# A change to a kernel

A Trainium2 kernel in raw Bass. Each change is traced through the code before it is run; then its result is given, and at the end why.

## The inputs

From the reference program:

~~~python
D_MODEL = 1024
BATCH = 1
SEQ = 256
DEPTH = 1
HEAD_DIM = 64
N_NSA_HEADS = 8
N_NSA_KV = 2
NSA_REP = N_NSA_HEADS // N_NSA_KV
N_FOX_HEADS = 4
N_SB_HEADS = 4
D_NSA = N_NSA_HEADS * HEAD_DIM
D_FOX = N_FOX_HEADS * HEAD_DIM
D_SB = N_SB_HEADS * HEAD_DIM
D_MIX = D_NSA + D_FOX + D_SB
N_NSA_BRANCH = 3
CMP_LEN = 32
CMP_STRIDE = 16
CMP_HIDDEN = 128
SEL_LEN = 64
SEL_TOPK = 16
WINDOW = 512
Q_BLOCK = 128
N_EXPERTS = 32
TOP_K = 4
D_EXPERT = D_MODEL
SWIGLU_LIMIT = 7.0
SWIGLU_ALPHA = 1.702
MOE_BLOCK = 256
DEEPNORM_ALPHA = (2 * DEPTH) ** 0.25
DEEPNORM_BETA = (8 * DEPTH) ** -0.25
LN_EPS = 1e-5
RMS_EPS = 1e-6
NEG_INF = -1e30
FORGET_BIAS_INIT = 3.0
COL_NSA_Q = D_NSA
COL_NSA_KV = N_NSA_BRANCH * 2 * N_NSA_KV * HEAD_DIM
COL_NSA_GATE = N_NSA_BRANCH * N_NSA_HEADS
COL_FOX_QKV = 3 * D_FOX
COL_FOX_F = N_FOX_HEADS
COL_SB_QKV = 3 * D_SB
OFF_NSA_KV = COL_NSA_Q
OFF_NSA_GATE = OFF_NSA_KV + COL_NSA_KV
OFF_FOX_QKV = OFF_NSA_GATE + COL_NSA_GATE
F32 = jnp.float32
~~~

The reference program's inputs, by name, type and shape:

~~~text
x: float32 [1, 256, 1024]
w_in: float32 [1, 1024, 2844]
b_in: float32 [1, 2844]
cmp_pos_k: float32 [1, 32, 64]
cmp_pos_v: float32 [1, 32, 64]
cmp_w1_k: float32 [1, 2048, 128]
cmp_w2_k: float32 [1, 128, 64]
cmp_w1_v: float32 [1, 2048, 128]
cmp_w2_v: float32 [1, 128, 64]
g_out: float32 [1, 1024]
w_out: float32 [1, 1024, 1024]
ln1_g: float32 [1, 1024]
ln1_b: float32 [1, 1024]
router_w: float32 [1, 1024, 32]
router_b: float32 [1, 32]
w_gate_up: float32 [1, 32, 1024, 2048]
b_gate_up: float32 [1, 32, 2048]
w_down: float32 [1, 32, 1024, 1024]
b_down: float32 [1, 32, 1024]
ln2_g: float32 [1, 1024]
ln2_b: float32 [1, 1024]
~~~

## The kernel

This version passes the check below. Parts that the changes do not touch are left out, as marked.

~~~python
from contextlib import ExitStack
import concourse.bass as bass
from concourse import mybir
ALU = mybir.AluOpType
ACT = mybir.ActivationFunctionType
AX = mybir.AxisListType
F32 = mybir.dt.float32
BF16 = mybir.dt.bfloat16
U32 = mybir.dt.uint32
I32 = mybir.dt.int32
P = 128
TOKENS = 256
TB = TOKENS // P
D = 1024
KT = D // P
DH = 64
CMP_LEN, CMP_STRIDE, CMP_BLOCKS = 32, 16, 16
N_EXPERTS = 32
TOP_K = 4
PAIRS = N_EXPERTS // 2
IN_ORDER = 3
SLOTS = 64
XSLOTS = 32
MAX_EXTRA = (TOKENS - SLOTS) // XSLOTS
EXPERTS_PADDED = N_EXPERTS + 2
GU_CHUNKS = 4
DN_CHUNKS = 4
assert KT == 2 * GU_CHUNKS == 2 * DN_CHUNKS
ALPHA = 2.0 ** 0.25
SCALE = DH ** -0.5
LN_EPS, RMS_EPS = 1e-5, 1e-6
LIMIT, SWIGLU_ALPHA = 7.0, 1.702
MASKED = -1e30
NOT_ROUTED = -4096.0
N_ROWS, G_OUT_COL = 57, 49
GELU_C = 0.7978845608028654
C_Q, C_KC, C_VC, C_KS, C_VS, C_KW, C_VW, C_GATE = 0, 512, 640, 768, 896, 1024, 1152, 1280
C_FQ, C_FK, C_FV, C_FF, C_BQ, C_BK, C_BV, D_IN = 1304, 1560, 1816, 2072, 2076, 2332, 2588, 2844
V_SEL, V_WIN, V_GATE, V_FOX, V_F, V_SB, V_COLS = 0, 128, 256, 280, 536, 540, 796
W_IN_GROUPS = [(C_KC, C_KS), (C_KS, C_FQ), (0, C_KC), (C_FQ, C_FV), (C_FV, C_BQ), (C_BQ, C_BV), (C_BV, D_IN)]
def slope(head):
    return 2.0 ** (-8.0 * (head + 1) / 8)
def hybrid_layer(nc, x, w_in, b_in, pos_k, pos_v, w1_k, w2_k, w1_v, w2_v, g_out, w_out, ln1_g, ln1_b,
                 router_w, router_b, w_gu, b_gu, w_dn, b_dn, ln2_g, ln2_b, out):
    with ExitStack() as ctx:
        def sb(name, cols, dt=F32):
            return ctx.enter_context(nc.sbuf_tensor(name, [P, cols], dt))
        def sem(name):
            return ctx.enter_context(nc.semaphore(name))
        GU = KT * 2 * D
        WB = sb("WB", 2 * GU + KT * D)
        reg_b, reg_a, reg_dn = WB[:, 0:GU], WB[:, GU:2 * GU], WB[:, 2 * GU:2 * GU + KT * D]
        gu_slot = [reg_a.rearrange("p (k n) -> p k n", k=KT), reg_b.rearrange("p (k n) -> p k n", k=KT)]
        dn_slot = reg_dn.rearrange("p (k n) -> p k n", k=KT)
        def dn_rows(e, k, n, last=False):
            if e == 1 and k < 2:
                return dn_odd[:, k:k + n, :]
            return (dn_last if last else dn_slot)[:, k:k + n, :]
# ... lines 59 to 67 left out
        def w_cols(grp, k, c, n):
            a = W_IN_GROUPS[grp][0]
            return w_in_g[grp][:, k, c - a:c - a + n]
        wo_sb = dn_slot
        def carver(region):
            at = [0]
            def take(cols, **shape):
                a = region[:, at[0]:at[0] + cols]
                at[0] += cols
                if shape:
                    names = " ".join(shape)
                    a = a.rearrange(f"p ({names}) -> p {names}", **shape)
                return a
            return take
        X = sb("X", TB * D)
# ... lines 83 to 86 left out
        bgu = S1[:, KT * TOKENS:KT * TOKENS + 512]
        S2 = sb("S2", 6400)
# ... lines 89 to 114 left out
        CT = take(TB * P, b=TB, t=P)
        oh = take(TB * P, b=TB, s=P)
        sel = take(2 * SLOTS, e=2, s=SLOTS)
# ... lines 118 to 122 left out
        K = sb("K", 1142)
# ... lines 124 to 126 left out
        pidx = take(4)
# ... lines 128 to 141 left out
        ecnt = take(2)
        row1 = take(16)
        before = take(2 * P)
# ... lines 145 to 149 left out
        QUARTER = GU // GU_CHUNKS
# ... lines 151 to 163 left out
        V = take(TB * V_COLS, b=TB, c=V_COLS)
# ... lines 165 to 168 left out
        L = [take(768) for _ in range(3)]
        PT = [take(768) for _ in range(2)]
# ... lines 171 to 176 left out
        VCZ = take(512, h=8, d=DH)
# ... lines 178 to 197 left out
        def first_keys(a):
            return a.rearrange("p (h c) -> p h c", h=2)[:, :, 0:256]
        def last_keys(a):
            return a.rearrange("p (h c) -> p h c", h=2)[:, :, 256:384]
# ... lines 202 to 220 left out
        PB = [ctx.enter_context(nc.psum_tensor(f"PB{i}", [P, 512], F32)) for i in range(8)]
# ... lines 222 to 230 left out
        s_gul = [[sem(f"s_gul{e}{c}") for c in range(GU_CHUNKS)] for e in range(2)]
# ... lines 232 to 242 left out
        NL = len(outputs) - 2
# ... lines 244 to 257 left out
        NU = len(units)
        NSA = 8
# ... lines 260 to 266 left out
        def need(eng, what):
            n, v = ready[what]
            eng.wait_ge(s[n], v)
        def chain(eng, name):
            n = [0]
            def link(ins):
                n[0] += 1
                ins.then_inc(s[name], 1)
                eng.wait_ge(s[name], n[0])
            return link
        @block.sync
        def _(sp_):
# ... lines 279 to 281 left out
            for i, (a, b) in enumerate(W_IN_GROUPS):
# ... lines 283 to 286 left out
                if i == 1:
                    for c, n, at, _ in toks.values():
                        sp.dma_start(bV[:, at:at + n], b_in[0:1, c:c + n].broadcast_to([P, n])).then_inc(s["bv_ld"], 16)
            gu_v = w_gu[0].rearrange("e (h p m) n -> e p h m n", p=P, h=2)
            dn_v = w_dn[0].rearrange("e (h p m) n -> e p h m n", p=P, h=2)
            def load_gu(i, par, c):
                kk = KT // GU_CHUNKS
                src = gu_v[2 * i + par] if isinstance(i, int) else gu_v[bass.ds(2 * i + par, 1)].rearrange("e p h m n -> (e p) h m n")
                sp.dma_start(gu_slot[par][:, kk * c:kk * c + kk, :], src[:, c // 2, 2 * (c % 2):2 * (c % 2) + 2, :]).then_inc(s_gul[par][c], 16)
            def load_dn(i, par, c):
                kk = KT // DN_CHUNKS
                src = dn_v[2 * i + par] if isinstance(i, int) else dn_v[bass.ds(2 * i + par, 1)].rearrange("e p h m n -> (e p) h m n")
                sp.dma_start(dn_rows(par, kk * c, kk, isinstance(i, int) and 2 * i + par == N_EXPERTS - 1), src[:, c // 2, 2 * (c % 2):2 * (c % 2) + 2, :]).then_inc(s_dnl[par][c], 16)
            def count_extra_blocks(e):
                n = sp.value_load(nx[0:1, e:e + 1] if isinstance(e, int) else nx[0:1, bass.ds(e, 1)], min_val=0, max_val=MAX_EXTRA)
                sp.reg_add(xcount, xcount, n)
            def use_by_extra_blocks(c):
                return sp.snap(sp.snap(xcount, min_val=0, max_val=96) * 4 + (c + 1), min_val=1, max_val=4 * 97)
# ... lines 305 to 316 left out
            for t, src in ((lng, ln1_g), (lnb, ln1_b)):
                sp.dma_start(t, src[0:1, :].broadcast_to([P, D])).then_inc(s["ln_ld"], 16)
            sp.dma_start(rw.rearrange("p (h m) e -> p h m e", h=2),
                         router_w[0].rearrange("(h p m) e -> p h m e", p=P, h=2)).then_inc(s["ln_ld"], 16)
# ... lines 321 to 336 left out
            load_dn(0, 1, 0)
            def next_gu(i, par, chunks=range(GU_CHUNKS)):
                for c in chunks:
                    xc = use_by_extra_blocks(c)
                    sp.wait_ge(s["guc"], i * (2 * GU_CHUNKS) + (par * GU_CHUNKS + c + 1))
                    sp.wait_ge(s["xguc"], xc)
                    load_gu(i + 1, par, c)
            def next_dn(i, par, chunks=range(1, DN_CHUNKS)):
                for c in chunks:
                    xc = use_by_extra_blocks(c)
                    sp.wait_ge(s["dn_used"], i * (2 * DN_CHUNKS) + (par * DN_CHUNKS + c + 1))
                    sp.wait_ge(s["xdnc"], xc)
                    if c == 0:
                        load_dn(i + 1, par, c)
                    else:
                        load_dn(i + par, 1 - par, c)
# ... lines 353 to 374 left out
            count_extra_blocks(N_EXPERTS - 2)
            sp.wait_ge(s["guc"], (N_EXPERTS - 1) * GU_CHUNKS)
            sp.wait_ge(s["xguc"], use_by_extra_blocks(GU_CHUNKS - 1))
            for c in range(1, DN_CHUNKS):
                load_dn(PAIRS - 1, 1, c)
            for t, src in ((fg, ln2_g), (fb, ln2_b)):
                sp.dma_start(t, src[0:1, :].broadcast_to([P, D])).then_inc(s["ln2_ld"], 16)
            for b in range(TB):
                for h in range(2):
# ... lines 384 to 453 left out
            def reciprocal_deviation(n):
                pool.wait_ge(s["lnstat"], n + 1)
                o = 24 + 4 * (n % 2)
                pool.tensor_tensor(st[:, o + 2:o + 3], st[:, o + 1:o + 2], half[:, 0:1], ALU.pow).then_inc(s["lnp"], 1)
# ... lines 458 to 462 left out
        def _(act):
# ... lines 464 to 478 left out
            for n in range(4):
                act.dma_start(bgu[32 * n:32 * n + N_EXPERTS, :], b_gu[0][:, 512 * n:512 * n + 512]).then_inc(s["bgu_ld"], 16)
            for b in (1, 3):
                act.wait_ge(s["xt_ps"], b + 1)
# ... lines 483 to 486 left out
            def bias_copy(dst, src, name, p0, p1):
                return act.activation(dst, src, ACT.Identity, bias=cols[p0:p1, bcol[name]:bcol[name] + 1])
# ... lines 489 to 513 left out
            def exps(u):
                act.wait_ge(s["ttr"], u + 1)
                l = L[u % 3]
                for c, (a, b) in enumerate(((0, 128), (128, 256), (256, 512), (512, 768))):
                    ins = act.activation(l[:, a:b], l[:, a:b], ACT.Exp, bias=nmx[u % 3][:, c:c + 1],
                                         accum_out=sm[u % 3][:, c:c + 1])
                ins.then_inc(s["exp"], 1)
            def pta(u):
                act.wait_ge(s["pts"], 2 * u + 1)
                if u >= 2:
                    act.wait_ge(s["pv"], u - 1)
                act.activation(PT[u % 2][:, 0:384], PB[4][:, 0:384], ACT.Copy).then_inc(s["pta"], 1)
            def squares(i):
                kind, r = o_order[i]
                last = {"nsa": 2 * r + 2, "fox": 9 + r, "sb": NU + 1 + r}[kind]
                act.wait_ge(s["pv"], last)
                ps = PB[6 + i % 2][:, 0:256]
                g = {"nsa": 0, "fox": 1, "sb": 2}[kind]
                first = r == 0
                if not first:
                    act.wait_ge(s["ssq_acc"], sum(1 for k, rr_ in o_order[:i] if rr_ > 0))
                link(act.activation(ssq[:, g, :] if first else sq, ps, ACT.Square))
                act.activation(oT[:, i, :], ps, ACT.Copy, scale=cols[:, G_OUT_COL + i:G_OUT_COL + i + 1]).then_inc(s["oscaled"], 1)
# ... lines 537 to 590 left out
            def slots_to_sbuf(h, bank, n):
                act.wait_ge(s["ga"], n)
                act.activation(xg[:, 4 * h:4 * h + 4, :].rearrange("p k s -> p (k s)"), PB[bank][:, :], ACT.Copy)\
                   .then_inc(s["xg_ok"], 1)
# ... lines 595 to 598 left out
            def extra_slots():
                act.reg_add(xcount, xcount, 1)
                xc = act.snap(xcount, min_val=1, max_val=96)
                act.wait_ge(s["xga"], xc)
                act.activation(xrows, PB[7][:, 0:256], ACT.Copy).then_inc(s["xgs"], 1)
                act.wait_ge(s["xgt"], xc)
                act.activation(yx[:, 0:KT * XSLOTS], PB[7][:, 256:512], ACT.Copy).then_inc(s["xxg"], 1)
            def extra_sigmoid():
                act.wait_ge(s["xgok"], act.snap(xcount, min_val=1, max_val=96))
                act.activation(act_x[0:64, :], gt[0:64, :], ACT.Gelu_apprx_sigmoid).then_inc(s["xsig"], 1)
            def extra_act_copy():
                xc = act.snap(xcount, min_val=1, max_val=96)
                act.wait_ge(s["xct"], xc)
                act.activation(CTx[:, :, :].rearrange("p b t -> p (b t)"), PB[7][:, 0:256], ACT.Copy)\
                   .then_inc(s["xctd"], 1)
                act.wait_ge(s["xat"], xc)
                act.activation(actTx[:, :, :].rearrange("p c s -> p (c s)"), PB[6][:, 0:256], ACT.Copy)\
                   .then_inc(s["xactT"], 1)
            def extra_outputs():
                act.wait_ge(s["xdnc"], act.snap(act.snap(xcount, min_val=0, max_val=96) * 4 + DN_CHUNKS, min_val=1, max_val=4 * 97))
                act.activation(yx, PB[6][:, :], ACT.Copy).then_inc(s["xyd"], 1)
            def sigmoid(n):
                act.wait_ge(s["g_ok"], n)
                act.activation(act_sb, gt, ACT.Gelu_apprx_sigmoid).then_inc(s["sig"], 1)
            def act_columns(bank, n):
                act.wait_ge(s["at"], n)
                act.activation(actT[:, :, :].rearrange("p c s -> p (c s)"), PB[bank][:, :], ACT.Copy)\
                   .then_inc(s["actT"], 1)
            def combine_weights(n):
                act.wait_ge(s["ct"], n)
                act.wait_ge(s["comb"], n)
                act.activation(CT[:, :, :].rearrange("p b t -> p (b t)"), PB[6][:, 0:256], ACT.Copy)\
                   .then_inc(s["ct_sb"], 1)
            def expert_output(e, n, bank=7):
                act.wait_ge(s["dn_used"], n * DN_CHUNKS)
                act.activation(ysb[64 * e:64 * e + 64, 1, :], PB[bank][64:128, :], ACT.Copy).then_inc(s["ysb_ok"], 1)
            def extra_blocks(t):
                n = act.value_load(nx[0:1, t:t + 1] if isinstance(t, int) else nx[0:1, bass.ds(t, 1)], min_val=0,
                                   max_val=MAX_EXTRA)
                with act.If(n > 0):
                    with act.Fori(0, n):
                        extra_slots()
                        extra_sigmoid()
                        extra_act_copy()
                        extra_outputs()
                act.nop()
# ... lines 645 to 670 left out
        def _(pe):
            mm_, tr = pe.matmul, pe.transpose
            def every_fourth(a, m):
                return a.rearrange("p (q m) -> p m q", m=4)[:, m, :]
            def mm(o, l, r, start, stop):
                return mm_(o, l, r, start=start, stop=stop, skip_group_check=True)
# ... lines 677 to 688 left out
            pe.wait_ge(s["xt_sb"], 4)
            def stay_busy(bank, n):
                for _ in range(n):
                    mm(bank[:, 0:2 * P], ident, before, True, True)
# ... lines 693 to 761 left out
            def transposes(u):
                pe.wait_ge(s["scaled"], u + 1)
                l = L[u % 3]
                for h in range(2):
                    if u >= 1:
                        pe.wait_ge(s["pta" if h == 0 else "ptb"], u)
                    elif h == 0:
                        pe.wait_ge(s["pct_sb"], 1)
# ... lines 770 to 797 left out
            def gate_sums():
                pe.wait_ge(s["logf"], 1)
                pe.wait_ge(s["tables"], 11)
                pe.wait_ge(s["ttr"], NSA)
                mm(PB[3][:, 0:4], le_ones[:, 0:P], lf[:, 0, :], True, True)
                mm(PB[3][:, 4:8], le_ones[:, P:256], lf[:, 0, :], False, False)
                mm(PB[3][:, 4:8], le_ones[:, 0:P], lf[:, 1, :], False, True).then_inc(s["clq"], 1)
            def gate_rows():
                pe.wait_ge(s["clq_sb"], 1)
                pe.wait_ge(s["logf"], 3)
                for h in range(4):
                    ps = PB[2 + h // 2][:, 256 * (h % 2):256 * (h % 2) + 256]
                    mm(ps, lfb[:, 0, h, :], le_ones, h % 2 == 0, False)
                    ins = mm(ps[:, P:256], lfb[:, 1, h, :], le_ones[:, 0:P], False, True)
                ins.then_inc(s["fb_ps"], 1)
# ... lines 813 to 830 left out
            def sb_scores(j):
                for b in range(TB):
                    for h in range(2):
                        d = slice(DH * h, DH * h + DH)
                        ins = mm(PB[h][:, 256 * b:256 + P * b], bk[d, j, P * b:P * b + P], bq[d, j, P * b:256], b == 0, True)
                ins.then_inc(s["zs"], 1)
            def sb_sums(j):
                pe.wait_ge(s["spm"], j + 1)
                v0 = PB[2 * j + 1][:, :].rearrange("p (h t) -> p h t", h=2)
                v1 = PB[2 * j][:, 0:256].rearrange("p (h t) -> p h t", h=2)
                mm(v0, neg_ge, first_keys(sp[j]), True, False)
                mm(v0[:, :, P:256], le_ones[:, P:256], last_keys(sp[j]), False, True)
                mm(v1, neg_ge, last_keys(sp[j]), True, True).then_inc(s["incl"], 1)
            def sb_values(j):
                i = 6 + j
                pe.wait_ge(s["oscaled"], i - 1)
                pe.wait_ge(s["aexp"], j + 1)
                for h in range(2):
                    c = V_SB + P * j + DH * h
                    o = PB[6 + i % 2][64 * h:64 * h + 64, :]
                    mm(o[:, 0:256], V[:, 0, c:c + DH], zm[j][:, 384 * h:384 * h + 256], True, False)
                    ins = mm(o[:, P:256], V[:, 1, c:c + DH], zm[j][:, 384 * h + 256:384 * h + 384], False, True)
                ins.then_inc(s["pv"], 1)
            def group_squares(g):
                pe.wait_ge(s["ssq_acc"], (3, 4, 5)[g])
                if g > 0:
                    pe.wait_ge(s["rms_in"], g)
                for b in range(TB):
                    mm(PB[0][:, 2 * g + b:2 * g + b + 1], ssq[:, g, P * b:P * b + P], ones1, g == 0 and b == 0,
                       True).then_inc(s["ssqm"], 1)
# ... lines 861 to 912 left out
            for b in range(TB):
                if b == 1:
                    stay_busy(PB[3], 5)
                for h in range(2):
                    pe.wait_ge(s["x1ok"], 2 * b + h + 1)
                    if b == 1 and h == 0:
                        pe.wait_ge(s["ymix"], 12)
                    for k in range(4):
# ... lines 921 to 925 left out
                if b == 0:
                    pe.wait_ge(s["ymix"], 11)
                stay_busy(PB[3], 1)
                for k in range(KT):
                    if k % 4 == 0:
                        pe.wait_ge(s["x1tsb"], 2 * b + k // 4 + 1)
                    q = 32 * (k % 4)
                    ins = mm(PB[b][q:q + 32, 0:P], rw[:, k, :], x1T[:, k, P * b:P * b + P], k < 4, k >= 4)
                ins.then_inc(s["lgp"], 1)
                pe.wait_ge(s["lgc"], b + 1)
                mm(PB[b][:, 256:256 + N_EXPERTS], lgT[:, b, :], fold, True, True).then_inc(s["lgt"], 1)
            pe.wait_ge(s["route"], 1)
            mm(PB[2][:, 0:32], before[:, 0:P], msk[:, 0, :], True, False)
            mm(PB[2][:, 32:64], before[:, P:256], msk[:, 0, :], False, False)
            mm(PB[2][:, 64:96], before[:, P:256], msk[:, 0, :], False, False)
            stay_busy(PB[3], 2)
            pe.wait_ge(s["route"], 2)
            mm(PB[2][:, 32:64], before[:, 0:P], msk[:, 1, :], False, False)
            mm(PB[2][:, 64:96], before[:, P:256], msk[:, 1, :], False, True).then_inc(s["cntp"], 1)
            stay_busy(PB[3], 2)
            acc = lambda b, h: PB[2 * b + h]
            def gather(h, bank, parts=range(4)):
                for k in parts:
                    for b in range(TB):
                        ins = mm(PB[bank][:, P * k:P * k + P], x_sb[:, b, P * (4 * h + k):P * (4 * h + k) + P],
                                 oh[:, b, :], k == 0 and b == 0, b == TB - 1)
                if k == 3:
                    ins.then_inc(s["ga"], 1)
            def combine(parts=range(4)):
                for n in parts:
                    b, h = n // 2, n % 2
                    ins = mm(acc(b, h)[:, :], CT[:, b, :], ysb[:, h, :], False, False)
                if n == 3:
                    ins.then_inc(s["comb"], 1)
            def gate_up_chunk(c, e):
                for k in range(2 * c, 2 * c + 2):
                    for n in range(4):
                        ins = mm(PB[4 + n // 2][64 * (n % 2):64 * (n % 2) + 64, :], xg[:, k, 64 * e:64 * e + 64],
                                 gu_slot[e][:, k, 512 * n:512 * n + 512], k == 0, False)
                return ins
            def extra_gate_up_chunk(c, e):
                for k in range(2 * c, 2 * c + 2):
                    for n in range(4):
                        ins = mm(PB[6][32 * n:32 * n + 32, :], xgx[:, k % 2, k // 2, :],
                                 gu_slot[e][:, k, 512 * n:512 * n + 512], k == 0, False)
                return ins
            def gate_up_bias(e):
                for n in range(4):
                    ins = mm(PB[4 + n // 2][64 * (n % 2):64 * (n % 2) + 64, :], sel[32 * n:32 * n + 32, e, :],
                             bgu[32 * n:32 * n + 32, :], False, True)
                return ins
            def extra_gate_up_bias(e):
                for n in range(4):
                    ins = mm(PB[6][32 * n:32 * n + 32, :], sel[32 * n:32 * n + 32, e, 0:XSLOTS],
                             bgu[32 * n:32 * n + 32, :], False, True)
                return ins
            def gate_up(e, loaded, n):
                for c in range(GU_CHUNKS):
                    pe.wait_ge(s_gul[e][c], 16 * loaded)
                    gate_up_chunk(c, e).then_inc(s["guc"], 1)
                pe.wait_ge(s["oht"], n)
                gate_up_bias(e).then_inc(s["gu"], 1)
            def down_chunk(c, e, last=False):
                rows_ = actT_last if last else actT
                bank = PB[4 if last else 7]
                for k in range(2 * c, 2 * c + 2):
                    for h in range(2):
                        ins = mm(bank[64 * h:64 * h + 64, :], rows_[:, k % 4, 64 * (k // 4):64 * (k // 4) + 64],
                                 dn_rows(e, k, 1, last)[:, 0, 512 * h:512 * h + 512], k == 0, k == KT - 1)
                return ins
            def extra_down_chunk(c, e, last):
                for k in range(2 * c, 2 * c + 2):
                    for h in range(2):
                        r = 64 * h + 32 * (k % 2)
                        ins = mm(PB[6][r:r + 32, :], actTx[:, k % 4, 32 * (k // 4):32 * (k // 4) + 32],
                                 dn_rows(e, k, 1, last)[:, 0, 512 * h:512 * h + 512], k < 2, k >= KT - 2)
                return ins
            def down(e, loaded, n, between=None):
                last = isinstance(n, int) and n == N_EXPERTS
                pe.wait_ge(s["actT"], n)
                if not last:
                    pe.wait_ge(s["ysb_ok"], n)
                    pe.wait_ge(s["ysb_dv"], n)
                for c in range(DN_CHUNKS):
                    pe.wait_ge(s_dnl[e][c], 16 * loaded)
                    down_chunk(c, e, last).then_inc(s["dn_used"], 1)
                    if between is not None:
                        between(c)
            def act_transposes(n):
                pe.wait_ge(s["act"], n)
                for c in range(4):
                    ins = tr(PB[5][:, P * c:P * c + P], every_fourth(act_sb, c), ident)
                ins.then_inc(s["at"], 1)
            def weight_transposes():
                for b in range(TB):
                    ins = tr(PB[6][:, P * b:P * b + P], ohw[:, b, :], ident)
                ins.then_inc(s["ct"], 1)
            pe.wait_ge(s["ohs"], 1)
            gather(0, 6)
            gather(1, 7)
            def expert_weight_transposes():
                pe.wait_ge(s["wts_ok"], 1)
                for r in range(4):
                    ins = mm(PB[1][32 * r:32 * r + 32, 0:P], lg[:, r // 2, :], ident, True, True)
                ins.then_inc(s["wt_ps"], 1)
            def expert_biases():
                pe.wait_ge(s["nx_ok"], 1)
                for r in range(4):
                    b, h = r // 2, r % 2
                    ins = mm(acc(b, h)[:, :], CT[32 * r:32 * r + 32, 0, :], ysb[32 * r:32 * r + 32, h, :], True, False)
                ins.then_inc(s["comb"], 1)
            xcount = pe.alloc_register("pe_extra_blocks")
            pe.reg_mov(xcount, 0)
            def extra_gather():
                pe.reg_add(xcount, xcount, 1)
                xc = pe.snap(xcount, min_val=1, max_val=96)
                pe.wait_ge(s["xoh"], xc)
                for b in range(TB):
                    for q in range(4):
                        ins = mm(PB[7][32 * q:32 * q + 32, 0:256], ohx[:, b, :], x_sb[:, b, 256 * q:256 * q + 256],
                                 b == 0, b == TB - 1)
                ins.then_inc(s["xga"], 1)
                pe.wait_ge(s["xgs"], xc)
# ... lines 1049 to 1052 left out
            def extra_act_transposes():
                xc = pe.snap(xcount, min_val=1, max_val=96)
                pe.wait_ge(s["xact"], pe.snap(xc + 1, min_val=2, max_val=97))
                for b in range(TB):
                    ins = tr(PB[7][:, P * b:P * b + P], ohwx[:, b, :], ident)
                ins.then_inc(s["xct"], 1)
                for c in range(4):
                    ins = tr(PB[6][:, 64 * c:64 * c + 64], every_fourth(act_x[0:64, :], c), ident[0:64, 0:64])
                ins.then_inc(s["xat"], 1)
            def extra_combine():
                xc = pe.snap(xcount, min_val=1, max_val=96)
                pe.wait_ge(s["xyd"], xc)
                for b in range(TB):
                    for h in range(2):
                        mm(acc(b, h)[:, :], CTx[64 * h:64 * h + 64, b, :], yx[64 * h:64 * h + 64, :], False, False)
            def extra_blocks(e, loaded, t, slots_copied, weights_copied, outputs_copied):
                count = pe.value_load(nx[0:1, t:t + 1] if isinstance(t, int) else nx[0:1, bass.ds(t, 1)], min_val=0,
                                      max_val=MAX_EXTRA)
                with pe.If(count > 0):
                    with pe.Fori(0, count):
                        pe.wait_ge(s["ysb_ok"], outputs_copied + 1)
                        pe.wait_ge(s["ysb_dv"], outputs_copied + 1)
                        pe.wait_ge(s["ct_sb"], weights_copied)
                        pe.wait_ge(s["xg_ok"], slots_copied)
                        extra_gather()
                        for c in range(GU_CHUNKS):
                            extra_gate_up_chunk(c, e).then_inc(s["xguc"], 1)
                        extra_gate_up_bias(e).then_inc(s["xgu"], 1)
                        extra_act_transposes()
                        xc = pe.snap(xcount, min_val=1, max_val=96)
                        pe.wait_ge(s["xctd"], xc)
                        pe.wait_ge(s["xactT"], xc)
                        for c in range(DN_CHUNKS):
                            pe.wait_ge(s_dnl[e][c], 16 * loaded)
                            extra_down_chunk(c, e, isinstance(t, int) and t == N_EXPERTS - 1).then_inc(s["xdnc"], 1)
                        extra_combine()
                pe.nop()
            expert_weight_transposes()
            pe.wait_ge(s["xg_ok"], 2)
            pe.wait_ge(s["bgu_ld"], 64)
            gate_up(0, 1, 1)
            pe.wait_ge(s["ysb_ok"], 1)
            pe.wait_ge(s["bdn_ld"], 64)
            expert_biases()
            extra_blocks(0, 1, 0, 2, 0, 0)
            weight_transposes()
            act_transposes(1)
            with pe.Fori(0, PAIRS - 1) as i:
                down(0, i + 1, 2 * i + 1)
                gate_up(1, i + 1, 2 * i + 2)
                pe.wait_ge(s["ct_sb"], i + 1)
                extra_blocks(1, i + 1, 2 * i + 1, 2 * i + 2, i + 1, 2 * i + 1)
                act_transposes(2 * i + 2)
                pe.wait_ge(s["ohs"], i + 2)
                gather(0, 6, range(2))
                def gather_rest(c):
                    if c == 1:
                        gather(0, 6, range(2, 4))
                    if c == 2:
                        gather(1, 4)
                down(1, i + 1, 2 * i + 2, gather_rest)
                pe.wait_ge(s["xg_ok"], 2 * i + 4)
                gate_up(0, i + 2, 2 * i + 3)
                pe.wait_ge(s["ysb_ok"], 2 * i + 3)
                pe.wait_ge(s["ysb_dv"], 2 * i + 3)
# ... lines 1118 to 1122 left out
            pe.wait_ge(s["actT"], N_EXPERTS - 1)
            gate_up(1, PAIRS, N_EXPERTS)
            def last_transposes(c):
                if c == 1:
                    act_transposes(N_EXPERTS)
# ... lines 1128 to 1133 left out
            for b in range(TB):
                for h in range(2):
                    mm(acc(b, h)[:, :], CT[:, b, :], ysb[:, h, :], False, True).then_inc(s["comb"], 1)
        @block.vector
        def _(dve):
            link = chain(dve, "v_self")
            ts, tt, stt, cp = dve.tensor_scalar, dve.tensor_tensor, dve.scalar_tensor_tensor, dve.tensor_copy
            dve.wait_ge(s["tables"], 3)
            dve.wait_ge(s["cst"], 1)
# ... lines 1143 to 1155 left out
            def evict(n):
# ... lines 1157 to 1163 left out
                if base in toks:
                    c, w, at, _ = toks[base]
                    ins = tt(V[:, int(name[-1]), at:at + w], ps[:, 0:w], bV[:, at:at + w], ALU.add)
                elif base[0] == "q":
                    ins = ts(qn[:, int(base[1]), :], ps[:, 0:256], bias(0, P), SCALE, ALU.add, ALU.mult)
# ... lines 1169 to 1184 left out
            dve.wait_ge(s["ev_dve"], ready["vw.1"][1])
            ts(gs, V[:, :, V_GATE:V_GATE + 24], -80.0, None, ALU.max).then_inc(s["g_in"], 1)
            dve.wait_ge(s["hid"], 1)
            cp(hx, PB[4][:, 0:P]).then_inc(s["hid"], 1)
# ... lines 1189 to 1213 left out
            tt(VCZ, PB[7][:, 0:DH].unsqueeze(1).broadcast_to([P, 8, DH]),
               vmask.unsqueeze(2).broadcast_to([P, 8, DH]), ALU.mult).then_inc(s["kcv_sb"], 1)
            evict(10)
            dve.wait_ge(s["csc"], 3)
            link(tt(Lc, PB[4][:, 256:512], cb.rearrange("p b h n -> p (b h n)"), ALU.add))
            Lc3 = Lc.rearrange("p (h n) -> p h n", n=16)
            link(dve.tensor_reduce(cmx, Lc3, AX.X, ALU.max))
            tt(Lc3, Lc3, cmx.unsqueeze(2).broadcast_to([P, 16, 16]), ALU.subtract).then_inc(s["cexp_in"], 1)
            evict(11)
            def compressed_probabilities():
                dve.wait_ge(s["cexp"], 1)
                link(dve.tensor_reduce(csm, Lc3, AX.X, ALU.add))
                link(dve.reciprocal(csm, csm))
                for b in range(TB):
                    c3 = csm[:, 8 * b:8 * b + 8].rearrange("p (r g) -> p r g", g=2)
                    ins = stt(c3, c3, avail[:, b:b + 1], gs[:, b, 0:8].rearrange("p (g r) -> p r g", g=2), ALU.mult,
                              ALU.mult)
                link(ins)
                tt(Lc3, Lc3, csm.unsqueeze(2).broadcast_to([P, 16, 16]), ALU.mult).then_inc(s["pc"], 1)
            def ttr(u):
                kind, r = units[u]
# ... lines 1235 to 1245 left out
                link(ins)
                ts(nmx[u % 3], m, -1.0, None, ALU.mult).then_inc(s["ttr"], 1)
            def scale(u):
                kind, r = units[u]
# ... lines 1250 to 1260 left out
            def ptb(u):
                dve.wait_ge(s["pts"], 2 * u + 2)
                if u >= 2:
                    dve.wait_ge(s["pv"], u - 1)
                cp(PT[u % 2][:, 384:768], PB[5][:, 0:384]).then_inc(s["ptb"], 1)
            def add_square(i):
                kind, r = o_order[i]
                if r > 0:
                    dve.wait_ge(s["oscaled"], i + 1)
                    a = ssq[:, {"nsa": 0, "fox": 1, "sb": 2}[kind], :]
                    tt(a, a, sq, ALU.add).then_inc(s["ssq_acc"], 1)
                    dve.wait_ge(s["ssq_acc"], sum(1 for _, q in o_order[:i + 1] if q > 0))
            for t in range(NSA + 3):
# ... lines 1274 to 1285 left out
                if t == 7:
# ... lines 1287 to 1289 left out
                    for b in range(TB):
                        cp(lfb[:, b, :, :], lf[:, b, :].unsqueeze(2).broadcast_to([P, 4, P])).then_inc(s["logf"], 1)
                if t == NSA + 1:
                    dve.wait_ge(s["clq"], 1)
# ... lines 1294 to 1303 left out
            def copy_sb_scores(j):
                dve.wait_ge(s["zs"], j + 1)
                cp(zc[j][:, 0:384], PB[0][:, 0:384])
                cp(zc[j][:, 384:768], PB[1][:, 0:384]).then_inc(s["zcp"], 1)
            def softplus(j):
                dve.wait_ge(s["sps"], j + 1)
                dve.wait_ge(s["zmk"], j + 1)
                link(stt(sp[j], zc[j], 0.0, sp[j], ALU.max, ALU.add))
                tt(sp[j], sp[j], strict_01, ALU.mult).then_inc(s["spm"], 1)
            def sb_exponent(j):
                dve.wait_ge(s["incl"], j + 1)
                tt(last_keys(zm[j]), last_keys(zm[j]), PB[2 * j][:, 0:256].rearrange("p (h t) -> p h t", h=2), ALU.add)
                tt(first_keys(zm[j]), first_keys(zm[j]), PB[2 * j + 1][:, :].rearrange("p (h t) -> p h t", h=2), ALU.add)\
                    .then_inc(s["arg"], 1)
# ... lines 1318 to 1332 left out
            def mean_square(g):
                dve.wait_ge(s["ssqm"], 2 * g + 2)
                ts(rms[:, 2 * g:2 * g + 2], PB[0][:, 2 * g:2 * g + 2], 1.0 / (512, 256, 256)[g], RMS_EPS, ALU.mult,
                   ALU.add).then_inc(s["rms_in"], 1)
            def add_mixed(n):
                g, b, h = op_order[n]
                dve.wait_ge(s["op"], n + 1)
                dve.wait_ge(s["rms_p"], g + 1)
                if n > 0:
                    dve.wait_ge(s["ymix"], n)
                yh = y[:, b, 512 * h:512 * h + 512]
                stt(yh, PB[op_bank[n]][:, :], rms[:, 2 * g + b:2 * g + b + 1], yh, ALU.mult, ALU.add)\
                    .then_inc(s["ymix"], 1)
# ... lines 1346 to 1357 left out
            def half_stats(v, b, h):
                return dve.bn_stats(st[:, 12 * b + 6 * h:12 * b + 6 * h + 6], v[:, b, 512 * h:512 * h + 512])
            def by_rows(a):
                return a.rearrange("p (m q) -> p q m", q=P)
            def in_order(a):
                return a.rearrange("p (q m) -> p q m", q=P)
            def norm(v, b, n, g, bt, dst, loaded, place=lambda a: a, view=lambda a: a):
                o = 24 + 4 * b
                link(dve.bn_aggr(st[:, o:o + 2], st[:, 12 * b:12 * b + 12]))
                ts(st[:, o + 1:o + 2], st[:, o + 1:o + 2], LN_EPS, None, ALU.add).then_inc(s["lnstat"], 1)
                dve.wait_ge(s[loaded], 48 if loaded == "ln_ld" else 32)
                for h in range(2):
                    c = slice(512 * h, 512 * h + 512)
# ... lines 1371 to 1386 left out
            def route(b):
                dve.wait_ge(s["lgt"], b + 1)
                link(tt(lg[:, b, :], PB[b][:, 256:256 + N_EXPERTS], rb, ALU.add))
                link(dve.max(m8[:, b, :], lg[:, b, :]))
                link(dve.max_index(idx8[:, 8 * b:8 * b + 8], m8[:, b, :], lg[:, b, :]))
                link(cp(idx4f[:, 4 * b:4 * b + 4], idx8[:, 8 * b:8 * b + 4]))
                link(tt(oh4[:, b, :, :], iota_s[:, 0:N_EXPERTS].unsqueeze(2).broadcast_to([P, N_EXPERTS, 4]),
                        idx4f[:, 4 * b:4 * b + 4].unsqueeze(1).broadcast_to([P, N_EXPERTS, 4]), ALU.is_equal))
                dve.tensor_reduce(msk[:, b, :], oh4[:, b, :, :], AX.X, ALU.add).then_inc(s["route"], 1)
                ts(lg[:, b, :], lg[:, b, :], m8[:, b, 0:1], None, ALU.subtract).then_inc(s["ract"], 1)
            dve.wait_ge(s["x1ok"], 2 * TB)
            route(0)
            dve.memset(posm[:, N_EXPERTS:, :], NOT_ROUTED)
            dve.memset(wts[:, N_EXPERTS:, :], 0.0)
            dve.memset(ecnt[:, 0:1], 0.0).then_inc(s["ysb_dv"], 1)
            link(dve.memset(ecnt[:, 1:2], 1.0))
            route(1)
            dve.wait_ge(s["cntp"], 1)
            dve.wait_ge(s["route"], 2)
            pm = posm[:, 0:N_EXPERTS, :].rearrange("p e b -> p b e")
            link(stt(pm, PB[2][:, 0:2 * N_EXPERTS].rearrange("p (b e) -> p b e", b=TB), -NOT_ROUTED, msk, ALU.add, ALU.mult))
            ts(pm, pm, NOT_ROUTED, None, ALU.add).then_inc(s["routed"], 1)
            dve.wait_ge(s["routed"], 1)
            tt(oh.rearrange("p b (e s) -> p b e s", e=2), iota_s.unsqueeze(1).unsqueeze(1).broadcast_to([P, TB, 2, SLOTS]),
               posm[:, 0:2, :].rearrange("p e b -> p b e").unsqueeze(3).broadcast_to([P, TB, 2, SLOTS]), ALU.is_equal)\
                .then_inc(s["ohs"], 1)
            count = PB[2][:, 64:96]
            n_sum = [oh4[:, 0, 8 * j:8 * j + 8, :].rearrange("p e k -> p (e k)") for j in range(2)]
            link(ts(n_sum[0], count, float(SLOTS), None, ALU.is_gt))
            for j in range(1, MAX_EXTRA):
                dst = nx[:, 0:N_EXPERTS] if j == MAX_EXTRA - 1 else n_sum[j % 2]
                ins = stt(dst, count, float(SLOTS + XSLOTS * j), n_sum[(j - 1) % 2], ALU.is_gt, ALU.add)
                if j < MAX_EXTRA - 1:
                    link(ins)
            ins.then_inc(s["nx_ok"], 1)
            for b in range(TB):
# ... lines 1423 to 1425 left out
                link(dve.reciprocal(row1[:, b:b + 1], row1[:, b:b + 1]))
                link(ts(lg[:, b, :], lg[:, b, :], row1[:, b:b + 1], None, ALU.mult))
                ins = cp(wts[:, 0:N_EXPERTS, b], lg[:, b, :])
                if b == 0:
                    link(ins)
            ins.then_inc(s["wts_ok"], 1)
            dve.wait_ge(s["wts_ok"], 1)
            def one_hots(step):
                ins = None
                for e in range(2):
                    for b in range(TB):
                        pc, wc = curp[:, 2 * e + b:2 * e + b + 1], curw[:, 2 * e + b:2 * e + b + 1]
                        ts(oh[:, b, 64 * e:64 * e + 64], iota_s, pc, None, ALU.is_equal)
                        ins = ts(ohw[:, b, 64 * e:64 * e + 64], iota_s, pc, wc, ALU.is_equal, ALU.mult)
                ins.then_inc(s["ohs"], 1)
            def expert_rows(e):
                ts(sel[:, e, :], pidx[:, 0:1].broadcast_to([P, SLOTS]), ecnt[:, e:e + 1], None, ALU.is_equal).then_inc(s["oht"], 1)
            def next_expert_rows(e, n):
                ts(ecnt[:, e:e + 1], ecnt[:, e:e + 1], 2.0, None, ALU.add).then_inc(s["cse"], 1)
                dve.wait_ge(s["cse"], n)
                expert_rows(e)
            for e in range(2):
                for b in range(TB):
                    ins = ts(ohw[:, b, 64 * e:64 * e + 64], iota_s, posm[:, e, b:b + 1], wts[:, e, b:b + 1],
                             ALU.is_equal, ALU.mult)
            ins.then_inc(s["xact"], 1)
            expert_rows(0)
            expert_rows(1)
            def activations(gate, up, rows, a, g_ok, clip, sig, done, count):
                g, u, a = gt[0:rows, :], ut[0:rows, :], a[0:rows, :]
                ts(g, gate, LIMIT, None, ALU.min).then_inc(s[g_ok], 1)
                ts(u, up, LIMIT, -LIMIT, ALU.min, ALU.max).then_inc(s[clip], 1)
                dve.wait_ge(s[clip], count)
                dve.wait_ge(s[sig], count)
                stt(a, u, 1.0, a, ALU.add, ALU.mult).then_inc(s[done], 1)
            xcount = dve.alloc_register("dve_extra_blocks")
            dve.reg_mov(xcount, 0)
            xexperts = dve.alloc_register("dve_experts_with_extra_blocks")
            dve.reg_mov(xexperts, 0)
            def extra_one_hots():
# ... lines 1466 to 1469 left out
                dve.wait_ge(s["xdnc"], earlier)
                ts(curx, curx, -float(XSLOTS), None, ALU.add).then_inc(s["xcur"], 1)
                dve.wait_ge(s["xcur"], xc)
                for b in range(TB):
                    ts(ohx[:, b, :], iota_s[:, 0:XSLOTS], curx[:, b:b + 1], None, ALU.is_equal)
                    for q in range(4):
                        ins = ts(ohwx[:, b, 32 * q:32 * q + 32], iota_s[:, 0:XSLOTS], curx[:, b:b + 1], xw[:, b:b + 1],
                                 ALU.is_equal, ALU.mult)
                ins.then_inc(s["xoh"], 1)
            def extra_activations(E1):
                xc = dve.snap(xcount, min_val=1, max_val=96)
                dve.wait_ge(s["act"], E1)
                dve.wait_ge(s["xact"], xc)
                dve.wait_ge(s["xgu"], xc)
                activations(PB[6][0:64, :], PB[6][64:128, :], 2 * XSLOTS, act_x, "xgok", "xclip", "xsig", "xact", xc)
            def expert_activations(n):
                dve.wait_ge(s["gu"], n)
                activations(PB[4][:, :], PB[5][:, :], P, act_sb, "g_ok", "clip", "sig", "act", n)
            def expert_output(e, n, bank=7):
                dve.wait_ge(s["dn_used"], n * DN_CHUNKS)
                cp(ysb[64 * e:64 * e + 64, 0, :], PB[bank][0:64, :]).then_inc(s["ysb_dv"], 1)
            def extra_count(t):
                return dve.value_load(nx[0:1, t:t + 1] if isinstance(t, int) else nx[0:1, bass.ds(t, 1)], min_val=0,
                                      max_val=MAX_EXTRA)
            def first_extra_slots(t):
                at = (lambda a: a[:, t:t + 1, :]) if isinstance(t, int) else (lambda a: a[:, bass.ds(t, 1), :])
                n = extra_count(t)
                with dve.If(n > 0):
                    ts(curx, at(posm).rearrange("p e b -> p (e b)"), -float(SLOTS - XSLOTS), None, ALU.add)
                    cp(xw, at(wts).rearrange("p e b -> p (e b)")).then_inc(s["xin"], 1)
                    dve.reg_add(xexperts, xexperts, 1)
                    extra_one_hots()
                dve.nop()
            def extra_blocks(t, activations_done):
                n = extra_count(t)
                with dve.If(n > 0):
                    extra_activations(activations_done)
                dve.nop()
                with dve.If(n > 1):
                    with dve.Fori(1, n):
                        extra_one_hots()
                        extra_activations(activations_done)
                dve.nop()
            def next_one_hots(i):
                cp(curp, posm[:, 2:4, :].rearrange("p e b -> p (e b)") if isinstance(i, int) else
                   posm[:, bass.ds(2 * i + 2, 2), :].rearrange("p e b -> p (e b)"))
                cp(curw, wts[:, 2:4, :].rearrange("p e b -> p (e b)") if isinstance(i, int) else
                   wts[:, bass.ds(2 * i + 2, 2), :].rearrange("p e b -> p (e b)")).then_inc(s["cur"], 1)
                dve.wait_ge(s["cur"], i + 1)
                dve.wait_ge(s["ct"], i + 1)
                dve.wait_ge(s["ga"], 2 * i + 2)
                one_hots(1)
# ... lines 1522 to 1549 left out
            for b in range(TB):
# ... lines 1551 to 1555 left out
                link(dve.bn_aggr(st[:, o:o + 2], st[:, 12 * b:12 * b + 12]))
                ts(st[:, o + 1:o + 2], st[:, o + 1:o + 2], LN_EPS, None, ALU.add).then_inc(s["lnstat"], 1)
            dve.wait_ge(s["ln2_ld"], 32)
            for b in range(TB):
# ... lines 1560 to 1569 left out
_INS = ['x', 'w_in', 'b_in', 'cmp_pos_k', 'cmp_pos_v', 'cmp_w1_k', 'cmp_w2_k', 'cmp_w1_v', 'cmp_w2_v', 'g_out', 'w_out',
        'ln1_g', 'ln1_b', 'router_w', 'router_b', 'w_gate_up', 'b_gate_up', 'w_down', 'b_down', 'ln2_g', 'ln2_b']
_OUTS = [((1, 256, 1024), 'float32')]
def kernel(**inputs):
# ... lines 1574 to 1579 left out
    for name in _INS:
        a = _np.ascontiguousarray(inputs[name])
        arrays[f"in_{name}_dram"] = a
        args.append(nc.dram_tensor(f"in_{name}_dram", a.shape, _mybir.dt.from_np(a.dtype), kind="ExternalInput").ap())
    for i, (shape, dtype) in enumerate(_OUTS):
        dt = _mybir.dt.from_np(_np.dtype(dtype))
        args.append(nc.dram_tensor(f"out_{i}_dram", shape, dt, kind="ExternalOutput").ap())
# ... lines 1587 to 1590 left out
~~~

## The check

Each version is built for the chip and then run in the instruction-level simulator with its race detector on. The run must end, and the outputs must be finite and agree with the reference within bounds. A version can fail by a data race, a semaphore race, a deadlock, NaN or inf, wrong values, a read of memory that it has not written, or a refusal by the build. The simulator fills memory that was never written with NaN and refuses most reads of bytes that still belong to an earlier tile. The race detector takes semaphore waits and drains, with what follows from them, as order. Queue order serves between TensorE's matmuls and transposes, except in the row-tile case below; on another engine it does not order a compute instruction's write after an earlier compute instruction's read, whatever the distance. It also counts as data races, when nothing orders them, two engines on one PSUM bank and 32-partition quadrant, reads included; two matmuls from different row tiles of one tiling mode into one bank and quadrant; and two Pool instructions in which different Q7 cores both read or both write the same 16 partitions, the cores being counted from each operand's start partition. A wait on an engine's compute instruction covers its earlier compute instructions. Most reads of SBUF or PSUM bytes last written under another tensor's name are refused, padding included.

## Change 1, to the kernel above

~~~diff
--- before.py
+++ after.py
@@ -942,7 +942,6 @@
             pe.wait_ge(s["route"], 2)
             mm(PB[2][:, 32:64], before[:, 0:P], msk[:, 1, :], False, False)
             mm(PB[2][:, 64:96], before[:, P:256], msk[:, 1, :], False, True).then_inc(s["cntp"], 1)
-            stay_busy(PB[3], 2)
             acc = lambda b, h: PB[2 * b + h]
             def gather(h, bank, parts=range(4)):
                 for k in parts:
@@ -957,11 +956,11 @@
                     ins = mm(acc(b, h)[:, :], CT[:, b, :], ysb[:, h, :], False, False)
                 if n == 3:
                     ins.then_inc(s["comb"], 1)
-            def gate_up_chunk(c, e):
+            def gate_up_chunk(c, e, biased=False):
                 for k in range(2 * c, 2 * c + 2):
                     for n in range(4):
                         ins = mm(PB[4 + n // 2][64 * (n % 2):64 * (n % 2) + 64, :], xg[:, k, 64 * e:64 * e + 64],
-                                 gu_slot[e][:, k, 512 * n:512 * n + 512], k == 0, False)
+                                 gu_slot[e][:, k, 512 * n:512 * n + 512], k == 0 and not biased, biased and k == KT - 1)
                 return ins
             def extra_gate_up_chunk(c, e):
                 for k in range(2 * c, 2 * c + 2):
@@ -969,10 +968,10 @@
                         ins = mm(PB[6][32 * n:32 * n + 32, :], xgx[:, k % 2, k // 2, :],
                                  gu_slot[e][:, k, 512 * n:512 * n + 512], k == 0, False)
                 return ins
-            def gate_up_bias(e):
+            def gate_up_bias(e, first=False):
                 for n in range(4):
                     ins = mm(PB[4 + n // 2][64 * (n % 2):64 * (n % 2) + 64, :], sel[32 * n:32 * n + 32, e, :],
-                             bgu[32 * n:32 * n + 32, :], False, True)
+                             bgu[32 * n:32 * n + 32, :], first, not first)
                 return ins
             def extra_gate_up_bias(e):
                 for n in range(4):
@@ -1020,6 +1019,9 @@
                 for b in range(TB):
                     ins = tr(PB[6][:, P * b:P * b + P], ohw[:, b, :], ident)
                 ins.then_inc(s["ct"], 1)
+            pe.wait_ge(s["bgu_ld"], 64)
+            pe.wait_ge(s["oht"], 1)
+            gate_up_bias(0, True)
             pe.wait_ge(s["ohs"], 1)
             gather(0, 6)
             gather(1, 7)
@@ -1033,6 +1035,8 @@
                 for r in range(4):
                     b, h = r // 2, r % 2
                     ins = mm(acc(b, h)[:, :], CT[32 * r:32 * r + 32, 0, :], ysb[32 * r:32 * r + 32, h, :], True, False)
+                    if r == 0:
+                        ins.then_inc(s["gu"], 1)
                 ins.then_inc(s["comb"], 1)
             xcount = pe.alloc_register("pe_extra_blocks")
             pe.reg_mov(xcount, 0)
@@ -1089,8 +1093,9 @@
                 pe.nop()
             expert_weight_transposes()
             pe.wait_ge(s["xg_ok"], 2)
-            pe.wait_ge(s["bgu_ld"], 64)
-            gate_up(0, 1, 1)
+            for c in range(GU_CHUNKS):
+                pe.wait_ge(s_gul[0][c], 16)
+                gate_up_chunk(c, 0, True).then_inc(s["guc"], 1)
             pe.wait_ge(s["ysb_ok"], 1)
             pe.wait_ge(s["bdn_ld"], 64)
             expert_biases()
@@ -1401,6 +1406,9 @@
             dve.memset(ecnt[:, 0:1], 0.0).then_inc(s["ysb_dv"], 1)
             link(dve.memset(ecnt[:, 1:2], 1.0))
             route(1)
+            def expert_rows(e):
+                ts(sel[:, e, :], pidx[:, 0:1].broadcast_to([P, SLOTS]), ecnt[:, e:e + 1], None, ALU.is_equal).then_inc(s["oht"], 1)
+            expert_rows(0)
             dve.wait_ge(s["cntp"], 1)
             dve.wait_ge(s["route"], 2)
             pm = posm[:, 0:N_EXPERTS, :].rearrange("p e b -> p b e")
@@ -1438,8 +1446,6 @@
                         ts(oh[:, b, 64 * e:64 * e + 64], iota_s, pc, None, ALU.is_equal)
                         ins = ts(ohw[:, b, 64 * e:64 * e + 64], iota_s, pc, wc, ALU.is_equal, ALU.mult)
                 ins.then_inc(s["ohs"], 1)
-            def expert_rows(e):
-                ts(sel[:, e, :], pidx[:, 0:1].broadcast_to([P, SLOTS]), ecnt[:, e:e + 1], None, ALU.is_equal).then_inc(s["oht"], 1)
             def next_expert_rows(e, n):
                 ts(ecnt[:, e:e + 1], ecnt[:, e:e + 1], 2.0, None, ALU.add).then_inc(s["cse"], 1)
                 dve.wait_ge(s["cse"], n)
@@ -1449,7 +1455,6 @@
                     ins = ts(ohw[:, b, 64 * e:64 * e + 64], iota_s, posm[:, e, b:b + 1], wts[:, e, b:b + 1],
                              ALU.is_equal, ALU.mult)
             ins.then_inc(s["xact"], 1)
-            expert_rows(0)
             expert_rows(1)
             def activations(gate, up, rows, a, g_ok, clip, sig, done, count):
                 g, u, a = gt[0:rows, :], ut[0:rows, :], a[0:rows, :]
@@ -1483,7 +1488,10 @@
                 dve.wait_ge(s["xgu"], xc)
                 activations(PB[6][0:64, :], PB[6][64:128, :], 2 * XSLOTS, act_x, "xgok", "xclip", "xsig", "xact", xc)
             def expert_activations(n):
-                dve.wait_ge(s["gu"], n)
+                if isinstance(n, int) and n == 1:
+                    dve.wait_ge(s["guc"], GU_CHUNKS)
+                else:
+                    dve.wait_ge(s["gu"], n)
                 activations(PB[4][:, :], PB[5][:, :], P, act_sb, "g_ok", "clip", "sig", "act", n)
             def expert_output(e, n, bank=7):
                 dve.wait_ge(s["dn_used"], n * DN_CHUNKS)
~~~

### Trace

1. The diff, hunk by hunk.
- `stay_busy(PB[3], 2)` after the `cntp` matmuls is removed (bank 3).
- `gate_up_chunk` gains `biased`; its start becomes `k == 0 and not biased`, its stop `biased and k == KT - 1` (banks 4, 5).
- `gate_up_bias` gains `first`; its flags become `first, not first` (banks 4, 5; `sel`, `bgu`).
- New on TensorE before `wait_ge(s["ohs"], 1)`: waits on `bgu_ld` 64 and `oht` 1, then `gate_up_bias(0, True)`.
- `expert_biases` increments `gu` on r = 0.
- `gate_up(0, 1, 1)` becomes four chunk calls with waits on `s_gul[0][c]` and increments of `guc`.
- On VectorE the definition of `expert_rows` and the call `expert_rows(0)` move to just after `route(1)`; `expert_rows(1)` stays.
- `expert_activations(1)` waits for `guc` >= 4 in place of `gu` >= 1.

2. Does removing the filler take an order away? `stay_busy` issues `mm(bank[:, 0:2 * P], ident, before, True, True)` with no wait and no increment. Bank 3 is later opened by `expert_biases` as `acc(1, 1)` with start True over all 128 output partitions. No result used bank 3 from that filler, so nothing goes with it.

3. Accumulation flags for expert 0. The bias matmuls with `first=True`: n = 0 writes PB[4] partitions 0-63, n = 1 PB[4] 64-127, n = 2 PB[5] 0-63, n = 3 PB[5] 64-127. The Trainium skill's PSUM page says that a start clears the bits of the bank on the 32-partition quadrants written. So n = 1 clears quadrants 2 and 3 only and does not touch the bits that n = 0 set on 0 and 1. All 512 columns are written, so every bit is set. Chunk c = 0, k = 0 then has start False and adds; k = 1 to 6 add; k = 7 adds with stop True. The sum is bias plus eight products, the same terms as before in another order, in fp32.

4. Is bank 4 or 5 touched between the bias and chunk 0? TensorE issues `gather(0, 6)` and `gather(1, 7)` (banks 6, 7), then `expert_weight_transposes` (bank 1), then the `xg_ok` wait. `gather(1, 4)` occurs only inside the `Fori` through `gather_rest`. No start reaches banks 4 or 5 in between, and the bits survive.

5. Row tiles. The bias matmuls have K = 32 at rows 0, 32, 64, 96. Within this one tiling mode, n = 0 and n = 1 share bank 4 but use different quadrants; likewise n = 2 and 3 in bank 5. The chunks have K = 128, another tiling mode, so the row-tile clause does not join them to the bias. Queue order serves between them.

6. Are banks 4 and 5 free at the new, earlier place? They could still be under read by ScalarE or VectorE from the output projection or the x1 transposes. TensorE has by then passed `wait_ge(s["ymix"], 12)`, where `add_mixed` counts 3 × 2 × 2 = 12 mixes, so every projection bank has been read. The copies of the transposes are waited for by `wait_ge(s["x1tsb"], 2 * b + k // 4 + 1)`, which reaches 4 at b = 1, k = 4. `route` reads PB[0] and PB[1], and the count reads PB[2]. Which banks the x1 transposes use lies in left-out lines, but the value 4 covers all four halves whichever they are.

7. The operand `bgu`. Four DMAs on ScalarE's queue each add 16 to `bgu_ld`, and TensorE waits for 64 before the bias. All 128 partitions are filled in four groups of 32. The columns start at `KT * TOKENS` in S1, a range of its own. The same wait stood just before the old gate-up, and those DMAs are issued at the head of ScalarE's program, so it cannot block on later work.

8. The operand `sel[:, 0, :]`. VectorE now writes it after `route(1)`. Its scalar `ecnt[:, 0:1]` was set by a memset before `link(dve.memset(ecnt[:, 1:2], 1.0))`; the link waits on the later memset, which covers the earlier one. So the same-engine read has its semaphore order. The increment is `oht` 1, which TensorE waits for. `expert_rows(1)` makes 2, matching `gate_up(1, ..., 2)`.

9. Could the earlier write of `sel` overwrite bytes still in use? `sel` lies in a carved region whose neighbours are left out. What newly precedes it is only the `cntp` wait. Since `route(1)` waits for `lgt` 2, TensorE's earlier logits matmuls, with their reads of `x1T` and `rw`, are complete. Between `lgt` 2 and `cntp` TensorE reads `before`, `msk` and `ident`: the `msk` the routing has just produced and constants that stay live. No printed read in that span can share these bytes. ScalarE's `ract` work uses `lg`, also live. The remaining possibility is an unseen alias used by another engine, which no printed line shows.

10. Who later rewrites `sel[:, 0, :]`? `next_expert_rows(0, ...)`, called from left-out lines. The old order came through `gu`. Now `expert_activations(1)` waits for `guc` >= `GU_CHUNKS` = 4. The fourth `guc` increment is on the last matmul of chunk 3, after the bias on the same queue; the skill's TensorE page says matmuls complete in program order, so the bias reads are covered. The extra blocks' use of `sel[:, 0, ...]` is followed by `xgu`, unchanged.

11. VectorE's reads of PB[4] and PB[5]. At `guc` = 4 all four chunks and the bias have landed. Only TensorE increments `guc`, and extra chunks use `xguc`, so 4 has a single meaning. TensorE then runs `expert_biases` on banks 0-3, extra blocks on banks 6, 7 and 0-3, and `weight_transposes` on bank 6. `act_transposes(1)` writes PB[5] only after `act` 1, which VectorE increments after its clip reads are waited for. No bank and quadrant is shared.

12. Semaphore counts. Old `gu`: 1 from `gate_up(0, 1, 1)`, 2 from `gate_up(1, ...)`. New: 1 from r = 0 of `expert_biases`, 2 as before; a middle value `2 * i + 2` is unchanged. The r = 0 and r = 3 matmuls are different instructions, so `gu` and `comb` each get one increment. Any unseen waiter on `gu` >= 1 gets it later but still after the whole gate-up. `guc` gets 4 from the new loop, so sync's thresholds `i * 8 + par * 4 + c + 1` hold.

13. Deadlock. TensorE's new wait on `oht` 1 needs `route(1)`, which needs `lgt` 2, already issued. VectorE's later wait on `cntp` needs matmuls issued before the new TensorE waits. VectorE then reaches `ohs` and `nx_ok` without needing the gate-up. The delayed `gu` 1 sits behind `ysb_ok` 1, `bdn_ld` 64 and `nx_ok`; VectorE's first activations no longer need it, and printed ScalarE work is driven by `g_ok`. No cycle appears.

14. Remaining names: `expert_rows` is defined before both `expert_rows(1)` and `next_expert_rows`. The default `biased=False, first=False` leaves `gate_up` exactly as it was: start at k = 0, bias last with stop.

15. Weighing. No certain fault is found. The riskiest new access is the early start write of banks 4 and 5, closed by `wait_ge(s["x1tsb"], ...)` reaching 4 and `ymix` 12; next is the early `sel` write, ordered after `lgt` 2. The forecast is that the version passes, with a small remainder for an alias in left-out carving lines.

Verdict before the run: it passes the check (chance of passing: 88 in 100).

### Result

The version failed with a data race.

~~~text
RaceCondition: Single-core race (core 0)
READ(S2) without proper synchronization with prior op WRITE(S2) which is DVE instruction #324, but this READ is only synchronized with DVE instructions through #323.
Prior Instruction I-3513 : DVE TensorScalarPtr wait:S[s_wts_ok]>=1 out=[dt.float32@S2_set+5440:[[6400, 128], [1, 64]]] in=[dt.float32@K_set+128:[[1142, 128], [1, 64]], dt.float32@K_set+196:[[1142, 128], [1, 1]], dt.float32@K_set+264:[[1142, 128], [1, 1]]] op0=AluOpType.is_equal reverse0=False op1=AluOpType.mult reverse1=False apply_transpose=False is_tensor_scalar_addr=False is_scalar_tensor_tensor=False is_tensor_tensor_scan=False negate_second_output=False 
Current Instruction I-2335 :  PE Matmult out=[dt.float32@PB6_set:[[512, 128], [1, 128]]] in=[dt.float32@K_set:[[1142, 128], [1, 128]], dt.float32@S2_set+5440:[[6400, 128], [1, 128]]] start_tensor_calc=True stop_tensor_calc=True is_transpose=True tile_size=(128, 128) tile_position=(0, 0) 
~~~

## Trying a fix

The message names a TensorE transpose in `weight_transposes` reading `S2_set+5440`, which is `ohw[:, 0, :]`, against VectorE #324, the first of the four `ohw` writes. TensorE is ordered only through #323, the increment of `wts_ok`. In the old order those writes ended in `xact` 1 and then came `expert_rows(0)` with `oht` 1, so `gate_up(0, 1, 1)`, waiting for `oht` 1, also covered `ohw`. Moving `expert_rows(0)` to just after `route(1)` set the fault off: `oht` 1 now precedes `ohw`. `act` 1 comes only in `act_transposes(1)`, after the read. The repair must order all four writes before the first transposes. A wait for `xact` 1 does so and keeps the early bias; `expert_rows(1)` has its own `oht` 2 wait.

~~~diff
--- before.py
+++ after.py
@@ -1101,4 +1101,5 @@
             expert_biases()
             extra_blocks(0, 1, 0, 2, 0, 0)
+            pe.wait_ge(s["xact"], 1)
             weight_transposes()
             act_transposes(1)
~~~

The first `xact` increment sits on the fourth `ohw` write and covers the three before it. VectorE reaches it without needing the transposes, so no deadlock arises. Later `xact` increments follow a VectorE wait on `xact`, so the count stays ordered; extra blocks can only have raised it. The remaining risk is a left-out reader that also leaned on the old `oht` or `gu` position, or an alias the first message hid. Chance of passing: 88 in 100.

The patched version passed the check.

The run confirms that the wait for `xact` 1 orders the four `ohw` writes before the transposes; the patched version was not run on a chip. It cures the fault and keeps the early bias of change 1. TensorE gives up only starting these transposes before `ohw` is whole. After an extra block the wait is already met, since `extra_act_transposes` waits for at least 2. No left-out alias or reader showed in this check.

## Why change 1 failed

The deciding rule is the check's: of an engine's compute instructions, a wait on one covers only that instruction and the earlier ones.

`weight_transposes()` reads `ohw` with no wait of its own. Before the change it was protected by a wait meant for another operand: `pe.wait_ge(s["oht"], n)` in `gate_up`, whose increment stood behind the `ohw` writes in VectorE's order.

The Trainium skill's architecture page calls unsynchronised access to the same memory a real hazard. No printed wait makes the four writes land before the transposes; whether a chip would read stale `ohw` was not run.

The trace in hindsight. Step 8 looked only at what the moved `expert_rows(0)` reads and writes: "The increment is `oht` 1, which TensorE waits for." It assumed that the increment served `sel` alone. Step 9's "What newly precedes it is only the `cntp` wait" is false too: the move carries `expert_rows(0)` ahead of the `routed` and `wts_ok` waits as well, and of the four `ohw` writes.

Step 11 passed `weight_transposes` "on bank 6" and checked only the PSUM side, never who writes its operand `ohw`. Printed code showed the gap: outside the extra blocks the waits between `gather(1, 7)` and `tr(PB[6][:, P * b:P * b + P], ohw[:, b, :], ident)` are `wts_ok`, `xg_ok`, `s_gul`, `ysb_ok`, `bdn_ld` and `nx_ok`. The `xact` wait in the extra blocks runs only when blocks exist.

Step 15's forecast "that the version passes" is therefore false. The left-out alias that it kept as its remainder was not the cause. The flag, quadrant and count work in steps 3, 5 and 12 holds, and the patched version keeps it.

To carry over. When an instruction carrying a semaphore increment is moved earlier on its engine, list every read and write that it used to follow. Then check that each access behind the wait that touches the same bytes, where either of the two is a write, or that comes from another engine to the same PSUM bank and 32-partition quadrant, reads included, is still ordered after them.
